# A change to a kernel

A Trainium2 kernel in raw Bass. Each change is traced through the code before it is run; then its result is given, and at the end why.

## The inputs

From the reference program:

~~~python
D_MODEL = 1024
BATCH = 1
SEQ = 256
DEPTH = 2
D_MIX = D_MODEL
D_MLSTM = D_MIX // 2
D_SB = D_MIX - D_MLSTM
H_MLSTM = 4
DH_MLSTM = D_MLSTM // H_MLSTM
H_SB = 8
DH_SB = D_SB // H_SB
CONV_K = 4
MLSTM_CHUNK = 64
SB_BLOCK = 128
P_IN = 4 * D_MLSTM + 2 * H_MLSTM + 3 * D_SB
D_FF_DENSE = 2752
N_EXPERTS = 8
TOP_K = 2
D_FF_EXPERT = 3584
N_DENSE_LAYERS = (DEPTH + 1) // 2
N_MOE_LAYERS = DEPTH // 2
EPS = 1e-6
M_INIT = -1e30
kernel_name = 'hybrid_mlstm_stickbreak_moe'
_drawn_inputs = setup_inputs
def setup_inputs(seed: int = 0) -> dict:
    key = jax.random.key(seed)
    ks = jax.random.split(key, 20)
    f32 = jnp.float32
    nrm = lambda k, shape, fan_in: jax.random.normal(k, shape, f32) * (fan_in ** -0.5)
    return {
        'x': jax.random.normal(ks[0], (BATCH, SEQ, D_MODEL), f32),
        'norm_mix_g': 1.0 + 0.02 * jax.random.normal(ks[1], (DEPTH, D_MODEL), f32),
        'w_in': nrm(ks[2], (DEPTH, D_MODEL, P_IN), D_MODEL),
        'b_igate': 0.1 * jax.random.normal(ks[3], (DEPTH, H_MLSTM), f32),
        'b_fgate': 3.0 + 3.0 * jax.random.uniform(ks[4], (DEPTH, H_MLSTM), f32),
        'conv_w': nrm(ks[5], (DEPTH, CONV_K, 2 * D_MLSTM), CONV_K),
        'conv_b': 0.02 * jax.random.normal(ks[6], (DEPTH, 2 * D_MLSTM), f32),
        'g_mlstm': 1.0 + 0.02 * jax.random.normal(ks[7], (DEPTH, D_MLSTM), f32),
        'g_sb': 1.0 + 0.02 * jax.random.normal(ks[8], (DEPTH, D_SB), f32),
        'w_out': nrm(ks[9], (DEPTH, D_MIX, D_MODEL), D_MIX),
        'norm_ffn_g': 1.0 + 0.02 * jax.random.normal(ks[10], (DEPTH, D_MODEL), f32),
        'ffn_w_gate': nrm(ks[11], (N_DENSE_LAYERS, D_MODEL, D_FF_DENSE), D_MODEL),
        'ffn_w_up': nrm(ks[12], (N_DENSE_LAYERS, D_MODEL, D_FF_DENSE), D_MODEL),
        'ffn_w_down': nrm(ks[13], (N_DENSE_LAYERS, D_FF_DENSE, D_MODEL), D_FF_DENSE),
        'w_router': nrm(ks[14], (N_MOE_LAYERS, D_MODEL, N_EXPERTS), D_MODEL),
        'moe_w_gate': nrm(ks[15], (N_MOE_LAYERS, N_EXPERTS, D_MODEL, D_FF_EXPERT), D_MODEL),
        'moe_w_up': nrm(ks[16], (N_MOE_LAYERS, N_EXPERTS, D_MODEL, D_FF_EXPERT), D_MODEL),
        'moe_w_down': nrm(ks[17], (N_MOE_LAYERS, N_EXPERTS, D_FF_EXPERT, D_MODEL), D_FF_EXPERT),
        'norm_final_g': 1.0 + 0.02 * jax.random.normal(ks[18], (D_MODEL,), f32),
    }
def setup_inputs(seed=0):
    import zlib
    import numpy as np
    out = dict(_drawn_inputs(seed))
    spreads = {}
    factors = {'b_igate': 38.205,
     'conv_b': 3.439,
     'g_mlstm': 2.902,
     'norm_final_g': 8.381,
     'g_sb': 3.972,
     'norm_ffn_g': 3.289}
    for name, (base, spread) in spreads.items():
        noise = np.random.default_rng([zlib.crc32(name.encode()), seed]).standard_normal(out[name].shape)
        drawn = base * np.exp(spread * noise) if base else spread * noise
        out[name] = __import__('jax').numpy.asarray(drawn.astype(out[name].dtype))
    for name, factor in factors.items():
        out[name] = (out[name] * factor).astype(out[name].dtype)
    return out
~~~

## The kernel

This version passes the check below. Parts that the changes do not touch are left out, as marked.

~~~python
from contextlib import ExitStack
import concourse.bass as bass
from concourse import mybir
F32 = mybir.dt.float32
F32R = mybir.dt.float32r
BF16 = mybir.dt.bfloat16
I32 = mybir.dt.int32
U32 = mybir.dt.uint32
ALU = mybir.AluOpType
ACT = mybir.ActivationFunctionType
AX = mybir.AxisListType
P = 128
TT = 2
D = 1024
KC = D // P
# ... lines 16 to 23 left out
F_DENSE = 2752
F_EXPERT = 3584
E = 8
FB = 512
NEG = -1e30
EPS = 1e-6
NRAW = 6
NSPLIT = 3
PIECE = 2048
QS, KS, VS, QM, KM, VM, OM = range(7)
BLOCKS = 7
FIRST_COLUMN = [SBC, SBC + 512, SBC + 1024, 0, DM, 2 * DM, 3 * DM]
OUT_PIECES = (2, 3, 0, 1)
MIX_PIECES = 2 * BLOCKS + 4
DENSE_FULL = F_DENSE // FB
TAIL = F_DENSE - DENSE_FULL * FB
FFN_PIECES = 6 * DENSE_FULL + 3
EB = F_EXPERT // FB
JOB_PIECES = 6 * EB
MIX_BASE = [0, MIX_PIECES + FFN_PIECES]
FFN_BASE = MIX_PIECES
# ... lines 45 to 52 left out
def gate_piece(f, half):
    return half if f == 0 else 4 + 6 * (f - 1) + half
def down_piece(f, half, blocks):
    return 8 + 6 * f + half if f < blocks - 1 else 6 * blocks - 2 + half
class Loop:
    def __init__(self):
        self.reg, self.per = None, {}
    def at(self, kind, value):
        return value if self.reg is None else self.reg * self.per[kind] + value
DUMP = E * P
def trunk(nc, x, w_in, b_igate, b_fgate, conv_w, conv_b, g_mlstm, g_sb, w_out,
# ... lines 64 to 68 left out
    with ExitStack() as ctx:
        def sb(name, shape, dt=F32):
            return ctx.enter_context(nc.sbuf_tensor(name, shape, dt))
        def sem(name):
            return ctx.enter_context(nc.semaphore(name))
        raw = sb("raw", [P, NRAW, PIECE])
        whi = sb("whi", [P, NSPLIT, PIECE], F32R)
        wlo = sb("wlo", [P, NSPLIT, PIECE], F32R)
# ... lines 77 to 79 left out
        xT_hi = sb("xT_hi", [P, KC, TT * P], F32R)
        xT_lo = sb("xT_lo", [P, KC, TT * P], F32R)
        with nc.sbuf_tensor("shift", [P, HM, 384], F32) as shift:
            pass
        hid_hi = sb("hid_hi", [P, 2, 1024], F32R)
        hid_lo = sb("hid_lo", [P, 2, 1024], F32R)
# ... lines 86 to 89 left out
        more = sb("more", [P, 1664])
# ... lines 91 to 97 left out
        ident = sb("ident", [P, P])
        ident_b = sb("ident_b", [P, P], BF16)
        zero_b = sb("zero_b", [P, P], BF16)
# ... lines 101 to 123 left out
        rstd = sb("rstd", [P, 2])
# ... lines 125 to 139 left out
        ps = ctx.enter_context(nc.psum_tensor("ps", [P, 8, 512], F32))
# ... lines 141 to 151 left out
        silu = scratch[:, 0:1024]
        prod = scratch[:, 1024:2048]
# ... lines 154 to 162 left out
        def token_scale(v):
            return rb[:].rearrange("p (o t) -> p o t", o=1).to_broadcast([P, v, TT * P])
# ... lines 165 to 175 left out
        arrived = [sem(f"arrived{i}") for i in range(NRAW)]
        hi_ready = sem("hi_ready")
        lo_ready = sem("lo_ready")
        piece_used = sem("piece_used")
# ... lines 180 to 190 left out
        gT_in = sem("gT_in")
        hT_ps = sem("hT_ps")
        hT_hi_ready = sem("hT_hi_ready")
        hT_ready = sem("hT_ready")
# ... lines 195 to 202 stand in the diff
        gain_in = [sem("gain_in0"), sem("gain_in1")]
        eps_ready = sem("eps_ready")
        consts = sem("consts")
# ... lines 206 to 215 left out
        rstd_ready = sem("rstd_ready")
# ... lines 217 to 256 left out
        sil_ready = sem("sil_ready")
        prod_ready = sem("prod_ready")
        hid_hi_ready = sem("hid_hi_ready")
        hid_ready = sem("hid_ready")
# ... lines 261 to 301 left out
        block = ctx.enter_context(nc.Block())
        Y_ROUTE, Y_FINAL = 8, 10
        MIX_SEAM, FFN_SEAM, ROUTE_SEAM = (0, 2), 1, 3
        PER_JOB = {"piece": JOB_PIECES, "block": EB, "job": 1, "tile": TT, "half": 2, "stored": 16,
                   "part": 2 * TT}
        @block.sync
        def _(sp):
            loop = Loop()
            def load(i, parts):
                if loop.reg is not None or i >= NRAW:
                    sp.wait_ge(lo_ready, loop.at("piece", i - NRAW + 1))
                for place, src in parts:
                    sp.dma_start(place, src).then_inc(arrived[i % NRAW], 16)
# ... lines 315 to 337 left out
            def first_rows_of(i, part, to):
                sp.dma_start(raw[:, i, PIECE // 2 * part:PIECE // 2 * (part + 1)]
# ... lines 340 to 342 left out
                             .rearrange("(k p) n -> p k n", p=P)).then_inc(to, 16)
# ... lines 344 to 352 left out
            wg, wu, wd = ffn_w_gate[0], ffn_w_up[0], ffn_w_down[0]
            for half in range(2):
                cols(n + half, wg, half, 0)
            for half in range(2):
                cols(n + 2 + half, wu, half, 0)
            with sp.Fori(0, DENSE_FULL - 1) as r:
                loop.reg, loop.per = r, {"piece": 6}
                for half in range(2):
                    cols(n + 4 + half, wg, half, (r + 1) * FB)
                for half in range(2):
                    cols(n + 6 + half, wu, half, (r + 1) * FB)
                for half in range(2):
                    two_rows(n + 8 + half, wd, r * FB + 256 * half)
# ... lines 366 to 374 stand in the diff
                n += 1
            v = raw[:, n % NRAW, :].rearrange("p (k n) -> p k n", k=2)
            load(n, [(v[:, 0], wd[c0:c0 + P, :]), (v[:, 1], wd[F_DENSE - P:, :])])
            mixer(1)
            def job(e, next_rows=False):
# ... lines 380 to 382 left out
                for f in range(EB):
                    for w, o in ((moe_w_gate, 0), (moe_w_up, 2)):
                        for half in range(2):
                            cols(n + gate_piece(f, half) + o, expert(w), half, f * FB)
# ... lines 387 to 411 left out
            for t in range(TT):
                for c in range(2):
# ... lines 414 to 417 left out
                    cs = slice(512 * c, 512 * c + 512)
                    sp.dma_start(out[0, t * P:(t + 1) * P, cs], y[:, t, cs]).then_inc(stored, 16)
            sp.wait_ge(stored, 16 * 2 * TT)
        @block.gpsimd
        def _(pool):
# ... lines 423 to 426 left out
            pool.memset(zero_b[:], 0.0).then_inc(zero_ready, 1)
# ... lines 428 to 588 left out
        def _(act):
            loop = Loop()
            done = [0]
# ... lines 592 to 596 left out
            def split(i):
                act.wait_ge(arrived[i % NRAW], arrival(i, loop))
                if loop.reg is not None or i >= NSPLIT:
                    act.wait_ge(piece_used, loop.at("piece", i - NSPLIT + 1))
                act.activation(whi[:, i % NSPLIT, :], raw[:, i % NRAW, :], ACT.Copy
                               ).then_inc(hi_ready, 1)
            def split_upto(i):
                while done[0] <= i:
                    split(done[0])
                    done[0] += 1
            def tables(name):
                act.preload_act_table_set(name)
            def square(u, m):
# ... lines 610 to 619 left out
                cs = slice(512 * c, 512 * c + 512)
# ... lines 621 to 630 left out
            def hT_copy(s, half, to, upto=KC):
                act.wait_ge(hT_ps, 4 * (s - 1) + 2 * half + TT)
                for c in range(min(4, upto - 4 * half)):
                    k = 4 * half + c
                    if s == FFN_SEAM and k == 2 * OUT_PIECES[3]:
                        act.wait_ge(piece_used, MIX_BASE[0] + MIX_PIECES)
# ... lines 637 to 643 stand in the diff
                    act.wait_ge(xT_ps, 2 * q + t + 1)
                    act.activation(xT_hi[:, 4 * half:4 * half + 4, t * P:(t + 1) * P],
                                   ps[:, bank + t, :].rearrange("p (c t) -> p c t", t=P), ACT.Copy
                                   ).then_inc(xT_hi_ready, 1)
            def seam(s):
                square(s, 0)
                square(s, 1)
                hT_copy(s, 0, xT_hi)
# ... lines 652 to 656 left out
            def mixer(l):
                n, q, s = MIX_BASE[l], 2 * l, MIX_SEAM[l]
                if l == 0:
                    def xT_high(k0, k1):
                        for k in range(k0, k1):
                            act.activation(xT_hi[:, k, :], xT_f[:, k, :], ACT.Copy,
                                           scale=gT[:, s, k:k + 1]).then_inc(hT_hi_ready, 1)
                    def high_part(i, c0, c1, ready):
                        act.activation(whi[:, i, c0:c1], raw[:, i, c0:c1], ACT.Copy).then_inc(ready, 1)
# ... lines 666 to 685 left out
                    act.activation(wif_hi[:], wif[:], ACT.Copy).then_inc(wif_hi_ready, 1)
# ... lines 687 to 765 left out
                for b in range(BLOCKS):
                    for half in range(2):
# ... lines 768 to 785 left out
                        if i == 11:
                            tables("silu_and_others")
                            for g in range(2):
                                act.wait_ge(conv_done, 4 * l + 2 * g + 2)
                                act.activation(qkc[:, 4 * g:4 * g + 4, :], qkc[:, 4 * g:4 * g + 4, :],
                                               ACT.Silu).then_inc(silu_done, 1)
# ... lines 792 to 812 left out
                split_upto(n + 2 * BLOCKS + 3)
                xT_copy_half(q + 1, 0, 0)
                split_upto(n + 2 * BLOCKS + 4)
                split_upto(n + 2 * BLOCKS + 5)
# ... lines 817 to 819 left out
            tables("sqrt_and_others")
            act.wait_ge(eps_ready, 1)
            mixer(0)
# ... lines 823 to 862 stand in the diff
            square(s, 1)
            hT_copy(s, 0, xT_f)
            square(s, 2)
# ... lines 866 to 869 left out
            split_upto(MOE_BASE + 2)
# ... lines 871 to 875 left out
            def gathered(o):
                for half in range(2):
                    act.wait_ge(xg_ps, loop.at("half", 2 * o + half + 1))
                    act.activation(xT_hi[:, 4 * half:4 * half + 4, 0:P],
                                   ps[:, 2 + half, :].rearrange("p (c t) -> p c t", t=P),
                                   ACT.Copy).then_inc(xg_hi_ready, 1)
            def scatter_matrix():
                act.wait_ge(scatT_ps, loop.at("job", 2 - E))
                act.activation(scatT[:], ps[:, 6, 0:256].rearrange("p (t c) -> p t c", t=TT),
                               ACT.Copy).then_inc(scatT_ready, 1)
            def e_silu(i, f):
                act.wait_ge(piece_used, loop.at("piece", n + i + 1))
                act.activation(silu[:, 0:512], ps[:, 2 * (f % 2), :], ACT.Silu).then_inc(e_sil, 1)
            def hid_high(f):
                act.wait_ge(e_hidT, loop.at("block", f + 1))
                if f >= 2:
                    act.wait_ge(piece_used, loop.at("piece", n + down_piece(f - 2, 1, EB) + 1))
                act.activation(hid_hi[:, f % 2, 0:512], ps[:, 4 + f % 2, :], ACT.Copy
                               ).then_inc(e_hid_hi, 1)
            def rest_of_job(then_next):
                for i in range(4, JOB_PIECES + (4 if then_next else 0)):
# ... lines 897 to 902 left out
                    for f in range(1, EB):
                        if i == gate_piece(f, 1):
                            hid_high(f - 1)
                            act.wait_ge(e_prod, loop.at("block", f))
# ... lines 907 to 909 left out
                    if i == JOB_PIECES - 1:
                        for c in range(2):
                            if c == 0:
                                act.wait_ge(o_sum, loop.at("job", 1))
                            else:
                                act.wait_ge(piece_used, loop.at("piece", n + JOB_PIECES))
# ... lines 916 to 968 left out
        def _(dve):
            loop = Loop()
            done = [0]
# ... lines 972 to 981 left out
            def split(i):
                dve.wait_ge(hi_ready, loop.at("piece", i + 1))
                dve.tensor_tensor(wlo[:, i % NSPLIT, :], raw[:, i % NRAW, :],
                                  whi[:, i % NSPLIT, :].bitcast(F32), ALU.subtract).then_inc(lo_ready, 1)
            def split_upto(i):
                while done[0] <= i:
                    split(done[0])
                    done[0] += 1
            gains_in = {1: 32, 4: 32, 5: 48, 6: 48}
            def norm_rows():
                dve.wait_ge(gain_in[0], gains_in[6])
                for t in range(TT):
                    dve.wait_ge(rms_ready, TT * 4 + t + 1)
                    dve.reciprocal(rstd[:, t:t + 1], rms[:, t:t + 1]).then_inc(rstd_ready, 1)
                    dve.wait_ge(rstd_ready, 4 + t + 1)
                    for c in range(2):
                        cs = slice(512 * c, 512 * c + 512)
# ... lines 999 to 1001 left out
            def reciprocals(s):
                dve.wait_ge(rms_ready, TT * (s + 1))
                dve.reciprocal(rstd[:], rms[:]).then_inc(rstd_ready, 1)
                dve.wait_ge(rstd_ready, s + 1)
            def token_diagonal(s):
                reciprocals(s)
                for t in range(TT):
                    dve.tensor_scalar(diag[:, t, :], ident[:], rstd[:, t:t + 1], None, ALU.mult
                                      ).then_inc(diag_ready, 1)
            def hT_rest(s, half):
                for c in range(4):
# ... lines 1013 to 1015 left out
                    dve.scalar_tensor_tensor(xT_lo[:, k, :], turned(s, half, c), gT[:, s, k:k + 1],
                                             xT_hi[:, k, :].bitcast(F32), ALU.mult, ALU.subtract
                                             ).then_inc(hT_ready, 1)
            def seam(s, used, first_piece):
# ... lines 1020 to 1026 stand in the diff
                    dve.wait_ge(xT_hi_ready, 2 * q + t + 1)
                    v = slice(4 * half, 4 * half + 4), slice(t * P, (t + 1) * P)
                    dve.tensor_tensor(xT_lo[:, v[0], v[1]],
                                      ps[:, bank + t, :].rearrange("p (c t) -> p c t", t=P),
                                      xT_hi[:, v[0], v[1]].bitcast(F32), ALU.subtract
                                      ).then_inc(xT_ready, 1)
# ... lines 1033 to 1039 stand in the diff
                    def xT_low(k0, k1):
                        for k in range(k0, k1):
                            dve.wait_ge(hT_hi_ready, k + 1)
                            dve.scalar_tensor_tensor(xT_lo[:, k, :], xT_f[:, k, :], gT[:, s, k:k + 1],
                                                     xT_hi[:, k, :].bitcast(F32), ALU.mult,
                                                     ALU.subtract).then_inc(hT_ready, 1)
                    def low_part(i, c0, c1, ready):
                        dve.tensor_tensor(wlo[:, i, c0:c1], raw[:, i, c0:c1],
                                          whi[:, i, c0:c1].bitcast(F32), ALU.subtract
# ... lines 1049 to 1065 left out
                    done[0] = 2
                    split_upto(n + 2)
                    dve.wait_ge(wif_hi_ready, 1)
                    dve.tensor_tensor(wif_lo[:], wif[:], wif_hi[:].bitcast(F32), ALU.subtract
                                      ).then_inc(wif_ready, 1)
                    dve.wait_ge(ident_ready, 1)
                    token_diagonal(s)
                    dve.wait_ge(consts, CONSTS)
                else:
# ... lines 1075 to 1081 stand in the diff
                        ins = dve.scalar_tensor_tensor(qsT[:], bank, DHS ** -0.5, token_scale(4),
                                                       ALU.mult, ALU.mult)
                    else:
                        g = b - QM
                        to = ksT[:] if b == KS else qkp[:, 4 * g:4 * g + 4, 3:259]
                        ins = dve.tensor_tensor(to, bank, token_scale(4), ALU.mult)
                    ins.then_inc(cols_out, 1)
                def convolve(g, part):
# ... lines 1090 to 1228 left out
            def add_row(used, s, m):
                if m < 3:
                    dve.wait_ge(sums_out, 3 * (s - 1) + m + 1)
                else:
                    dve.wait_ge(piece_used, used)
                c, t = m // TT, m % TT
                part = h[:, t, 512 * c:512 * c + 512]
                dve.tensor_tensor(part, part, ps[:, 4 + 2 * t + c, :], ALU.add).then_inc(h_ready, 1)
            def add_rows(used, s):
                for m in range(4):
                    if m == 3:
                        hT_rest(s, 0)
# ... lines 1241 to 1295 stand in the diff
                if part == 0:
                    dve.wait_ge(hi_ready, i + 1)
                c = slice(PIECE // 2 * part, PIECE // 2 * (part + 1))
                ins = dve.tensor_tensor(wlo[:, i % NSPLIT, c], raw[:, i % NRAW, c],
                                        whi[:, i % NSPLIT, c].bitcast(F32), ALU.subtract)
                if part == 0:
# ... lines 1302 to 1312 left out
            for k in range(ROUTE_ACT, KC):
                dve.tensor_scalar(xT_f[:, k, :], turned(s, 1, k - 4), gT[:, s, k:k + 1], None, ALU.mult
                                  ).then_inc(hT_ready, 1)
# ... lines 1316 to 1474 left out
        def _(pe):
            loop = Loop()
            def passes(acc, x_hi, x_lo, w_hi, w_lo, start, stop, weights_move):
                for m, (a, b) in enumerate(((x_hi, w_hi), (x_lo, w_hi), (x_hi, w_lo))):
                    lhs, rhs = (a, b) if weights_move else (b, a)
                    ins = pe.matmul(acc, lhs, rhs, start=start and m == 0, stop=stop and m == 2,
                                    skip_group_check=True)
                return ins
            def piece(i, k):
                pe.wait_ge(lo_ready, loop.at("piece", i + 1))
                return (whi[:, i % NSPLIT, :].rearrange("p (k n) -> p k n", k=k),
                        wlo[:, i % NSPLIT, :].rearrange("p (k n) -> p k n", k=k))
            def keep_busy(n, bank):
                for _ in range(n):
                    pe.matmul(ps[:, bank, 0:P], zero_b[:], zero_b[:], start=True, stop=True,
                              skip_group_check=True)
            def transpose_y(tiles, half, t, bank):
                pe.wait_ge(y_ready, tiles + t + 1)
                for c in range(4):
                    c0 = 512 * half + c * P
# ... lines 1495 to 1497 left out
            def transpose_h(s, half, t):
                pe.wait_ge(h_ready, 4 * (s - 1) + 2 * half + t + 1)
                if half == 1 and s < ROUTE_SEAM:
                    pe.wait_ge(hT_ready, 8 * s + 4)
                for c in range(4):
                    c0 = 512 * half + c * P
                    ins = pe.transpose(turned(s, half, c)[:, t * P:(t + 1) * P], h[:, t, c0:c0 + P],
                                       ident[:])
                ins.then_inc(hT_ps, 1)
            def first_columns_out(i, half, s):
                if i > 1:
                    pe.wait_ge(lo_ready, i + 1)
                hi, lo = (v[:, i % NSPLIT, :].rearrange("p (k n) -> p k n", k=4) for v in (whi, wlo))
                for two in range(2):
                    both = (2 * two, 2 * two + 1)
                    order = [(c, k) for c in range(4) for k in both]
                    if i == 0:
                        order = [(c, k) for k in both for c in range(4)]
                    if i == 1:
                        pe.wait_ge((second_lo, lo_ready)[two], (1, 2)[two])
                    for c, k in order:
                        acc = ps[:, c // 2, 256 * (c % 2):256 * (c % 2) + 256]
                        kk = 4 * half + k
                        if c == 0:
                            pe.wait_ge(hT_ready, 8 * s + kk + 1)
                            if i == 0:
                                pe.wait_ge(*((first_lo, k + 1) if k < 3 else (lo_ready, 1)))
                        ins = passes(acc, xT_hi[:, kk, :], xT_lo[:, kk, :],
                                     hi[:, k, c * P:(c + 1) * P], lo[:, k, c * P:(c + 1) * P],
                                     start=half == 0 and k == 0 and c % 2 == 0,
                                     stop=half == 1 and k == 3, weights_move=False)
                    if half == 0 and two == 0 and s:
                        for t in range(TT):
                            transpose_h(s, 1, t)
                ins.then_inc(piece_used, 1)
# ... lines 1533 to 1539 stand in the diff
                ins.then_inc(rb_ps, 1)
            def pair_sums(l, p):
                if p == 3:
                    pe.wait_ge(softp_ready, 4 * l + p + 1)
# ... lines 1544 to 1548 left out
                for a in range(2):
                    z = ps[:, 4 + a, :]
                    if p == 3:
                        later, all_ = tri_neg[:].bitcast(F32), neg1[:].bitcast(F32)
                        pe.matmul(z[:, 0:256], later, softp[:, a, 0:256], start=False, stop=False,
                                  skip_group_check=True)
                        pe.matmul(z[:, P:256], all_, softp[:, a, 256:384], start=False, stop=True,
                                  skip_group_check=True)
                        ins = pe.matmul(z[:, 256:384], later, softp[:, a, 256:384], start=False,
                                        stop=True, skip_group_check=True)
                    else:
                        for part, v in enumerate((soft_hi, soft_lo)):
                            pe.matmul(z[:, 0:384], tri_neg[:], v[:, a, :], start=False, stop=False,
                                      skip_group_check=True)
# ... lines 1563 to 1565 left out
            def columns_out(i, half, bank, between=None):
                hi, lo = piece(i, 4)
                for c in range(4):
                    acc = ps[:, bank + c // 2, 256 * (c % 2):256 * (c % 2) + 256]
                    for k in range(4):
                        kk = 4 * half + k
                        ins = passes(acc, xT_hi[:, kk, :], xT_lo[:, kk, :],
                                     hi[:, k, c * P:(c + 1) * P], lo[:, k, c * P:(c + 1) * P],
                                     start=half == 0 and k == 0 and c % 2 == 0,
                                     stop=half == 1 and k == 3, weights_move=False)
                    if c == 1 and between is not None:
                        pair_sums(*between)
                ins.then_inc(piece_used, 1)
            def tokens_out(i, half, bank, between=None):
                hi, lo = piece(i, 4)
                for t in range(TT):
                    s = slice(t * P, (t + 1) * P)
                    for k in range(4):
                        kk = 4 * half + k
                        ins = passes(ps[:, bank + t, :], xT_hi[:, kk, s], xT_lo[:, kk, s],
                                     hi[:, k, :], lo[:, k, :], start=half == 0 and k == 0,
                                     stop=half == 1 and k == 3, weights_move=True)
                    if t == 0 and between is not None:
                        pair_sums(*between)
                ins.then_inc(piece_used, 1)
            def two_rows_out(i, hi_of, lo_of, first, last, chunks=(0, 1), tiles=(0, 1), seam=None):
                hi, lo = piece(i, 2)
                order = [(t, c) for t in tiles for c in range(2)]
                if last:
                    order = [(t, c) for c in range(2) for t in tiles]
                for m, (t, c) in enumerate(order):
                    s = slice(c * 512, (c + 1) * 512)
                    for kk in chunks:
                        ins = passes(ps[:, 4 + 2 * t + c, :], hi_of(kk, t), lo_of(kk, t),
                                     hi[:, kk, s], lo[:, kk, s], start=first and kk == 0,
                                     stop=last and kk == 1, weights_move=True)
                    if last and m < 3:
                        ins.then_inc(sums_out, 1)
                    if last and m in (1, 2):
                        transpose_h(seam, 0, m - 1)
                if 1 in chunks and 1 in tiles:
                    ins.then_inc(piece_used, 1)
            def mixer(l):
# ... lines 1609 to 1667 left out
                def pair_values(p):
# ... lines 1669 to 1673 left out
                    for a in range(2):
# ... lines 1675 to 1678 left out
                        pe.matmul(ps[:, 7, o1], aT[:, a, P:256], vs[:, 0, s], start=True, stop=False,
                                  skip_group_check=True)
# ... lines 1681 to 1714 left out
                def out_rows(i, chunks=(0, 1), tiles=(0, 1)):
                    c0 = 2 * OUT_PIECES[i]
                    two_rows_out(n + 2 * BLOCKS + i,
                                 lambda kk, t: xT_hi[:, c0 + kk, t * P:(t + 1) * P],
                                 lambda kk, t: xT_lo[:, c0 + kk, t * P:(t + 1) * P],
                                 first=i == 0, last=i == 3, chunks=chunks, tiles=tiles, seam=s + 1)
# ... lines 1721 to 1738 left out
                out_rows(3)
            pe.wait_ge(zero_ready, 1)
            keep_busy(BEFORE_X, 6)
# ... lines 1742 to 1808 stand in the diff
                if m in (1, 2):
                    transpose_h(MIX_SEAM[1], 0, m - 1)
            ins.then_inc(piece_used, 1)
            mixer(1)
            s = ROUTE_SEAM
            def logits(k):
                if k < ROUTE_ACT:
                    pe.wait_ge(hT_hi_ready, 8 * s + k + 1)
                else:
                    pe.wait_ge(hT_ready, 8 * s + k - ROUTE_ACT + 1)
                for t in range(TT):
                    ins = pe.matmul(ps[:, 4 + 2 * t, 0:WIDE], xT_f[:, k, t * P:(t + 1) * P],
                                    wr[:, E * k:E * k + WIDE], start=k == 0, stop=k == KC - 1,
                                    skip_group_check=True)
# ... lines 1823 to 1831 left out
            logits(KC - 1).then_inc(route_ps, 1)
# ... lines 1833 to 1836 left out
            pe.matmul(ps[:, 5, 8:16], ones_b[:], ch[:, 0], start=True, stop=False,
                      skip_group_check=True)
            pe.matmul(ps[:, 5, 8:16], tri[:], ch[:, 1], start=False, stop=True, skip_group_check=True)
            for t in range(TT):
                ins = pe.matmul(ps[:, 5, 16:24], ones_b[:], ch[:, t], start=t == 0, stop=t == 1,
                                skip_group_check=True)
# ... lines 1843 to 1845 left out
            def gather(o, first=False):
                if o:
                    pe.wait_ge(x_slots_in, loop.at("stored", 16))
                else:
                    pe.wait_ge(slots_ready, TT if loop.reg is None else loop.at("tile", 6 - 2 * E))
                for c in range(KC):
# ... lines 1852 to 1854 left out
                    to = first_rows(c) if first else ps[:, 2 + c // 4, P * (c % 4):P * (c % 4) + P]
# ... lines 1856 to 1907 left out
            def scatter():
                for c in range(2):
                    pe.wait_ge(o_ready, loop.at("half", c + 3 - 2 * E))
                    for t in range(TT):
                        bank = ps[:, 2 + 2 * t + c, :]
                        pe.matmul(bank, scatT[:, t, :], o_hi[:, c, :], start=True, stop=False,
                                  skip_group_check=True)
# ... lines 1915 to 1923 left out
            def rest_of_job(then_next):
                for f in range(1, EB):
                    if f >= 2:
                        pe.wait_ge(e_prod, loop.at("block", f - 1))
# ... lines 1928 to 1954 left out
            with pe.Fori(E, JOBS) as j:
                with pe.If(j < jobs):
                    loop.reg = j
                    pe.wait_ge(job_done, loop.at("job", 1))
                    start_of_job()
# ... lines 1960 to 1966 stand in the diff
        'w_out', 'norm_ffn_g', 'ffn_w_gate', 'ffn_w_up', 'ffn_w_down', 'w_router', 'moe_w_gate',
        'moe_w_up', 'moe_w_down', 'norm_final_g']
def kernel(**inputs):
# ... lines 1970 to 1997 left out
~~~

## The check

Each version is built for the chip and then run in the instruction-level simulator with its race detector on. The run must end, and the outputs must be finite and agree with the reference within bounds. A version can fail by a data race, a semaphore race, a deadlock, NaN or inf, wrong values, a read of memory that it has not written, or a refusal by the build. The simulator fills memory that was never written with NaN and refuses most reads of bytes that still belong to an earlier tile. The race detector takes semaphore waits and drains, with what follows from them, as order. Queue order serves between TensorE's matmuls and transposes, except in the row-tile case below; on another engine it does not order a compute instruction's write after an earlier compute instruction's read, whatever the distance. It also counts as data races, when nothing orders them, two engines on one PSUM bank and 32-partition quadrant, reads included; two matmuls from different row tiles of one tiling mode into one bank and quadrant; and two Pool instructions in which different Q7 cores both read or both write the same 16 partitions, the cores being counted from each operand's start partition. A wait on an engine's compute instruction covers its earlier compute instructions. Most reads of SBUF or PSUM bytes last written under another tensor's name are refused, padding included.

## Change 1, to the kernel above

~~~diff
--- before.py
+++ after.py
@@ -195,8 +195,9 @@
         diag_ready = sem("diag_ready")
         rb_ps = sem("rb_ps")
         rb_ready = sem("rb_ready")
-        scaled = sem("scaled")
-        up_scaled = sem("up_scaled")
+        dense_hidT = sem("dense_hidT")
+        tail_zeros = sem("tail_zeros")
+        tail_prod = sem("tail_prod")
         xg_first = sem("xg_first")
         xg_first_hi = sem("xg_first_hi")
         exp_summed = sem("exp_summed")
@@ -366,9 +367,11 @@
             loop.reg = None
             n += 6 * DENSE_FULL - 2
             c0 = DENSE_FULL * FB
-            for w in (wg, wu):
-                v = raw[:, n % NRAW, 0:KC * TAIL].rearrange("p (k n) -> p k n", k=KC)
-                load(n, [(v, w[:, c0:].rearrange("(k p) n -> p k n", p=P))])
+            for half in range(2):
+                v = raw[:, n % NRAW, 0:8 * TAIL].rearrange("p (k n) -> p k n", k=4)
+                load(n, [(v[:, :, TAIL * m:TAIL * m + TAIL],
+                          w[half * 512:(half + 1) * 512, c0:].rearrange("(k p) n -> p k n", p=P))
+                         for m, w in enumerate((wg, wu))])
                 n += 1
             for half in range(2):
                 two_rows(n, wd, c0 - FB + 256 * half)
@@ -637,7 +640,7 @@
                     act.activation(to[:, k, :], turned(s, half, c), ACT.Copy,
                                    scale=gT[:, s, k:k + 1]).then_inc(hT_hi_ready, 1)
             def rb_copy(s):
-                act.wait_ge(rb_ps, s + 1)
+                act.wait_ge(rb_ps, s // 2 + 1)
                 act.activation(rb[:], ps[:, 5, 0:256], ACT.Copy).then_inc(rb_ready, 1)
             def xT_copy_half(q, half, bank):
                 for t in range(TT):
@@ -823,40 +826,42 @@
             seam(FFN_SEAM)
             split_upto(FFN_BASE + 2)
             tables("silu_and_others")
-            def gate_silu(f, width=1024):
-                act.wait_ge(scaled, loop.at("block", f + 1))
-                act.activation(silu[:, 0:width], silu[:, 0:width], ACT.Silu).then_inc(sil_ready, 1)
-            def hid_high_dense(f, width=1024):
-                act.wait_ge(prod_ready, loop.at("block", f + 1))
-                act.activation(hid_hi[:, f % 2, 0:width], prod[:, 0:width], ACT.Copy
-                               ).then_inc(hid_hi_ready, 1)
+            def gate_silu(f, last_piece, width=512):
+                act.wait_ge(piece_used, last_piece)
+                if f == 0:
+                    act.wait_ge(rstd_ready, FFN_SEAM + 1)
+                else:
+                    act.wait_ge(prod_ready, loop.at("half", TT * f))
+                for t in range(TT):
+                    act.activation(silu[:, 512 * t:512 * t + width], ps[:, t, 0:width], ACT.Silu,
+                                   scale=rstd[:, t:t + 1]).then_inc(sil_ready, 1)
+            def hid_high_dense(f, width=512):
+                for t in range(TT):
+                    act.wait_ge(dense_hidT, loop.at("half", TT * f + t + 1))
+                    act.activation(hid_hi[:, f % 2, 512 * t:512 * t + width], ps[:, 2 + t, 0:width],
+                                   ACT.Copy).then_inc(hid_hi_ready, 1)
             n = FFN_BASE
             for i in range(4):
-                if i == 1:
-                    rb_copy(FFN_SEAM)
                 split_upto(n + i + 3)
                 if i == 1:
-                    gate_silu(0)
-            hid_high_dense(0)
-            with act.Fori(0, (DENSE_FULL - 1) // 2) as r:
-                loop.reg, loop.per = r, {"piece": 12, "block": 2}
-                for f in (1, 2):
-                    for i in range(6):
-                        split(n + 4 + 6 * (f - 1) + i + 3)
-                        if i == 1:
-                            gate_silu(f)
-                        if i == 3:
-                            hid_high_dense(f)
-            loop.reg = None
-            done[0] = n + 4 + 24 + 3
+                    gate_silu(0, n + 2)
+            for f in range(1, DENSE_FULL):
+                for i in range(6):
+                    split_upto(n + 4 + 6 * (f - 1) + i + 3)
+                    if i == 0:
+                        hid_high_dense(f - 1)
+                    if i == 1:
+                        gate_silu(f, n + gate_piece(f, 1) + 1)
             n += 6 * DENSE_FULL - 2
             for i in range(4):
                 split_upto(n + i + 3)
                 if i == 0:
-                    gate_silu(DENSE_FULL, 512)
+                    hid_high_dense(DENSE_FULL - 1)
+                if i == 1:
+                    gate_silu(DENSE_FULL, n + 2, TAIL)
                     tables("sqrt_and_others")
-                if i == 1:
-                    hid_high_dense(DENSE_FULL, 512)
+                if i == 2:
+                    hid_high_dense(DENSE_FULL, 2 * P)
             mixer(1)
             s = ROUTE_SEAM
             square(s, 0)
@@ -1020,7 +1025,10 @@
                 add_rows(used, s)
                 split_upto(first_piece + 1)
                 hT_rest(s, 1)
-                token_diagonal(s)
+                if s == FFN_SEAM:
+                    reciprocals(s)
+                else:
+                    token_diagonal(s)
                 split_upto(first_piece + 2)
             def xT_rest_half(q, half, bank):
                 for t in range(TT):
@@ -1033,7 +1041,7 @@
             def mixer(l):
                 n, q, s = MIX_BASE[l], 2 * l, MIX_SEAM[l]
                 if l:
-                    dve.wait_ge(hid_ready, DENSE_FULL + 1)
+                    dve.wait_ge(hid_ready, TT * (DENSE_FULL + 1))
                 dve.memset(qkp[:, :, 0:3], 0.0).then_inc(dve_step, 1)
                 steps[0] += 1
                 if l == 0:
@@ -1075,7 +1083,7 @@
                     seam(s, n, n)
                 def evacuate(b):
                     dve.wait_ge(piece_used, n + 2 * b + 2)
-                    dve.wait_ge(rb_ready, s + 1)
+                    dve.wait_ge(rb_ready, l + 1)
                     bank = ps[:, 2 * (b % 2):2 * (b % 2) + 2, :].rearrange(
                         "p b (c t) -> p (b c) t", t=256)
                     if b == QS:
@@ -1241,55 +1249,55 @@
                     add_row(used, s, m)
             mixer(0)
             seam(FFN_SEAM, FFN_BASE, FFN_BASE)
-            def gate_scale(f, width=1024):
-                dve.wait_ge(piece_used, loop.at("piece", FFN_BASE + gate_piece(f, 1) + 1)
-                            if f < DENSE_FULL else FFN_BASE + 6 * DENSE_FULL - 1)
-                if f == 0:
-                    dve.wait_ge(rb_ready, FFN_SEAM + 1)
-                else:
-                    dve.wait_ge(prod_ready, loop.at("block", f))
-                dve.tensor_tensor(silu[:, 0:width].rearrange("p (c t) -> p c t", t=256),
-                                  ps[:, 0:width // 512, :].rearrange("p b (c t) -> p (b c) t", t=256),
-                                  token_scale(width // 256), ALU.mult).then_inc(scaled, 1)
-            def hidden(f, width=1024):
-                dve.wait_ge(piece_used, loop.at("piece", FFN_BASE + gate_piece(f, 1) + 3)
-                            if f < DENSE_FULL else FFN_BASE + 6 * DENSE_FULL)
-                dve.tensor_tensor(prod[:, 0:width].rearrange("p (c t) -> p c t", t=256),
-                                  ps[:, 2:2 + width // 512, :].rearrange("p b (c t) -> p (b c) t",
-                                                                         t=256),
-                                  token_scale(width // 256), ALU.mult).then_inc(up_scaled, 1)
-                dve.wait_ge(up_scaled, loop.at("block", f + 1))
-                dve.wait_ge(sil_ready, loop.at("block", f + 1))
-                dve.tensor_tensor(prod[:, 0:width], silu[:, 0:width], prod[:, 0:width], ALU.mult
-                                  ).then_inc(prod_ready, 1)
-                dve.wait_ge(hid_hi_ready, loop.at("block", f + 1))
-                dve.tensor_tensor(hid_lo[:, f % 2, 0:width], prod[:, 0:width],
-                                  hid_hi[:, f % 2, 0:width].bitcast(F32), ALU.subtract
-                                  ).then_inc(hid_ready, 1)
+            def hidden(f):
+                dve.wait_ge(piece_used, loop.at("piece", FFN_BASE + gate_piece(f, 1) + 3))
+                for t in range(TT):
+                    v = slice(512 * t, 512 * t + 512)
+                    dve.wait_ge(sil_ready, loop.at("half", TT * f + t + 1))
+                    dve.scalar_tensor_tensor(prod[:, v], ps[:, 2 + t, :], rstd[:, t:t + 1], silu[:, v],
+                                             ALU.mult, ALU.mult).then_inc(prod_ready, 1)
+            def hid_low_dense(f, width=512):
+                for t in range(TT):
+                    dve.wait_ge(hid_hi_ready, loop.at("half", TT * f + t + 1))
+                    v = slice(512 * t, 512 * t + width)
+                    dve.tensor_tensor(hid_lo[:, f % 2, v], ps[:, 2 + t, 0:width],
+                                      hid_hi[:, f % 2, v].bitcast(F32), ALU.subtract
+                                      ).then_inc(hid_ready, 1)
+            def tail_hidden():
+                for t in range(TT):
+                    dve.memset(prod[:, 512 * t + P:512 * t + TAIL], 0.0).then_inc(tail_zeros, 1)
+                for t in range(TT):
+                    dve.wait_ge(sil_ready, TT * DENSE_FULL + t + 1)
+                    dve.wait_ge(tail_zeros, TT)
+                    for c0, c1, to in ((0, P, 0), (P, TAIL, TAIL)):
+                        ins = dve.scalar_tensor_tensor(
+                            prod[:, 512 * t + to:512 * t + to + c1 - c0], ps[:, t, TAIL + c0:TAIL + c1],
+                            rstd[:, t:t + 1], silu[:, 512 * t + c0:512 * t + c1], ALU.mult, ALU.mult)
+                        ins.then_inc(tail_prod, 1)
             n = FFN_BASE
             for i in range(4):
-                if i == 1:
-                    gate_scale(0)
                 split_upto(n + i + 3)
             hidden(0)
             with dve.Fori(0, (DENSE_FULL - 1) // 2) as r:
-                loop.reg, loop.per = r, {"piece": 12, "block": 2}
+                loop.reg, loop.per = r, {"piece": 12, "half": 2 * TT}
                 for f in (1, 2):
                     for i in range(6):
-                        if i == 1:
-                            gate_scale(f)
                         split(n + 4 + 6 * (f - 1) + i + 3)
+                        if i == 0:
+                            hid_low_dense(f - 1)
                         if i == 3:
                             hidden(f)
             loop.reg = None
             done[0] = n + 4 + 24 + 3
             n += 6 * DENSE_FULL - 2
             for i in range(3):
+                split_upto(n + i + 3)
                 if i == 0:
-                    gate_scale(DENSE_FULL, 512)
-                split_upto(n + i + 3)
+                    hid_low_dense(DENSE_FULL - 1)
                 if i == 1:
-                    hidden(DENSE_FULL, 512)
+                    dve.wait_ge(piece_used, n + 2)
+                    tail_hidden()
+            hid_low_dense(DENSE_FULL, 2 * P)
             mixer(1)
             s = ROUTE_SEAM
             def split_half(i, part):
@@ -1533,7 +1541,7 @@
             def token_scales(s):
                 if s == 0:
                     pe.wait_ge(consts, CONSTS)
-                pe.wait_ge(diag_ready, TT * (s + 1))
+                pe.wait_ge(diag_ready, TT * (s // 2 + 1))
                 for t in range(TT):
                     ins = pe.matmul(ps[:, 5, t * P:(t + 1) * P], ones[:, 0:P], diag[:, t, :], start=True,
                                     stop=True, skip_group_check=True)
@@ -1742,67 +1750,90 @@
             pe.wait_ge(ident_ready, 1)
             mixer(0)
             n = FFN_BASE
+            def first_tokens_out(i, half, s):
+                hi, lo = piece(i, 4)
+                for two in range(2):
+                    for t, k in ((t, 2 * two + j) for t in range(TT) for j in range(2)):
+                        kk = 4 * half + k
+                        ts = slice(t * P, (t + 1) * P)
+                        if t == 0:
+                            pe.wait_ge(hT_ready, 8 * s + kk + 1)
+                        ins = passes(ps[:, t, :], xT_hi[:, kk, ts], xT_lo[:, kk, ts],
+                                     hi[:, k, :], lo[:, k, :], start=half == 0 and k == 0,
+                                     stop=half == 1 and k == 3, weights_move=True)
+                    if half == 0 and two == 0:
+                        for t in range(TT):
+                            transpose_h(s, 1, t)
+                ins.then_inc(piece_used, 1)
+            def hid_transposes(f, chunks=4):
+                for t in range(TT):
+                    if f < DENSE_FULL:
+                        pe.wait_ge(prod_ready, TT * f + t + 1)
+                    else:
+                        pe.wait_ge(tail_prod, 2 * t + 2)
+                        pe.wait_ge(hid_ready, TT * f)
+                    for c in range(chunks):
+                        ins = pe.transpose(ps[:, 2 + t, c * P:(c + 1) * P],
+                                           prod[:, 512 * t + c * P:512 * t + (c + 1) * P], ident[:])
+                    ins.then_inc(dense_hidT, 1)
             def gate_up(f):
                 i = n + gate_piece(f, 0)
-                if f:
-                    pe.wait_ge(scaled, loop.at("block", f))
                 for half in range(2):
                     if f == 0:
-                        first_columns_out(i + half, half, FFN_SEAM)
+                        first_tokens_out(i + half, half, FFN_SEAM)
+                        continue
+                    if half == 0:
+                        pe.wait_ge(sil_ready, TT * f)
                     else:
-                        columns_out(i + half, half, 0)
-                if f == 0:
-                    token_scales(FFN_SEAM)
-                else:
-                    pe.wait_ge(up_scaled, loop.at("block", f))
+                        hid_transposes(f - 1)
+                    tokens_out(i + half, half, 0)
+                if f:
+                    pe.wait_ge(hid_ready, TT * f)
                 for half in range(2):
-                    columns_out(i + 2 + half, half, 2)
-            def down(i, f):
-                pe.wait_ge(hid_ready, loop.at("block", f + 1))
+                    tokens_out(i + 2 + half, half, 2)
+            def down(i, f, between=None):
+                pe.wait_ge(hid_ready, TT * (f + 1))
                 for half in range(2):
                     def part(v):
-                        hv = v[:, f % 2, :].rearrange("p (k t) -> p k t", k=4)
-                        return lambda kk, t: hv[:, 2 * half + kk, t * P:(t + 1) * P]
-                    two_rows_out(i + half, part(hid_hi), part(hid_lo), first=False, last=False)
+                        hv = v[:, f % 2, :].rearrange("p (t k c) -> p t k c", t=TT, k=4)
+                        return lambda kk, t: hv[:, t, 2 * half + kk, :]
+                    two_rows_out(i + half, part(hid_hi), part(hid_lo), first=f == 0 and half == 0,
+                                 last=False)
+                    if half == 0 and between is not None:
+                        between()
             gate_up(0)
-            pe.wait_ge(rb_ready, FFN_SEAM + 1)
-            for b in range(4, 8):
-                for c in range(4):
-                    pe.matmul(ps[:, b, c * P:(c + 1) * P], zero_b[:], zero_b[:], start=c == 0,
-                              stop=False, skip_group_check=True)
-            with pe.Fori(0, (DENSE_FULL - 1) // 2) as r:
-                loop.reg, loop.per = r, {"piece": 12, "block": 2}
-                for f in (1, 2):
-                    gate_up(f)
-                    down(n + 8 + 6 * (f - 1), f - 1)
-            loop.reg = None
+            for f in range(1, DENSE_FULL):
+                gate_up(f)
+                down(n + down_piece(f - 1, 0, DENSE_FULL + 1), f - 1)
             n += 6 * DENSE_FULL - 2
-            for m in range(2):
-                pe.wait_ge((scaled, up_scaled)[m], DENSE_FULL)
+            pe.wait_ge(sil_ready, TT * DENSE_FULL)
+            for half in range(2):
+                if half:
+                    hid_transposes(DENSE_FULL - 1)
                 pe.wait_ge(lo_ready, n + 1)
-                hi = whi[:, n % NSPLIT, 0:KC * TAIL].rearrange("p (k n) -> p k n", k=KC)
-                lo = wlo[:, n % NSPLIT, 0:KC * TAIL].rearrange("p (k n) -> p k n", k=KC)
-                for c in range(2):
-                    s = slice(64 * c, 64 * c + P)
-                    for k in range(KC):
-                        ins = passes(ps[:, 2 * m, 256 * c:256 * c + 256], xT_hi[:, k, :],
-                                     xT_lo[:, k, :], hi[:, k, s], lo[:, k, s], start=k == 0,
-                                     stop=k == KC - 1, weights_move=False)
+                hi, lo = (v[:, n % NSPLIT, 0:8 * TAIL].rearrange("p (k n) -> p k n", k=4)
+                          for v in (whi, wlo))
+                for t in range(TT):
+                    ts = slice(t * P, (t + 1) * P)
+                    for k in range(4):
+                        kk = 4 * half + k
+                        ins = passes(ps[:, t, 0:2 * TAIL], xT_hi[:, kk, ts], xT_lo[:, kk, ts],
+                                     hi[:, k, :], lo[:, k, :], start=half == 0 and k == 0,
+                                     stop=half == 1 and k == 3, weights_move=True)
                 ins.then_inc(piece_used, 1)
                 n += 1
-            down(n, DENSE_FULL - 1)
+            down(n, DENSE_FULL - 1, lambda: hid_transposes(DENSE_FULL, 2))
             n += 2
-            pe.wait_ge(hid_ready, DENSE_FULL + 1)
+            pe.wait_ge(hid_ready, TT * (DENSE_FULL + 1))
             hi, lo = piece(n, 2)
-            hv = [v[:, DENSE_FULL % 2, 0:512].rearrange("p (k t) -> p k t", k=2)
+            hv = [v[:, DENSE_FULL % 2, :].rearrange("p (t k c) -> p t k c", t=TT, k=4)
                   for v in (hid_hi, hid_lo)]
             for m in range(4):
                 c, t = m // TT, m % TT
-                ts = slice(t * P, (t + 1) * P)
                 cs = slice(c * 512, (c + 1) * 512)
-                for kk, k0 in ((0, 0), (1, 64)):
-                    ins = passes(ps[:, 4 + 2 * t + c, :], hv[0][k0:, kk, ts], hv[1][k0:, kk, ts],
-                                 hi[k0:, kk, cs], lo[k0:, kk, cs], start=False, stop=kk == 1,
+                for kk in range(2):
+                    ins = passes(ps[:, 4 + 2 * t + c, :], hv[0][:, t, kk, :], hv[1][:, t, kk, :],
+                                 hi[:, kk, cs], lo[:, kk, cs], start=False, stop=kk == 1,
                                  weights_move=True)
                 if m < 3:
                     ins.then_inc(sums_out, 1)
@@ -1960,7 +1991,7 @@
                     rest_of_job(then_next=False)
 def arrival(i, loop):
     last = FFN_BASE + FFN_PIECES - 1
-    more = 16 if i >= last and (i - last) % NRAW == 0 else 0
+    more = 16 * sum(i >= d and (i - d) % NRAW == 0 for d in (last - 4, last - 3, last))
     n = 16 * (i // NRAW + 1) + more
     return n if loop.reg is None else loop.reg * (16 * (loop.per["piece"] // NRAW)) + n
 _INS = ['x', 'w_in', 'b_igate', 'b_fgate', 'conv_w', 'conv_b', 'g_mlstm', 'g_sb',
~~~

### Trace

1. The hunks in order.
- Semaphores: `scaled` and `up_scaled` go; `dense_hidT`, `tail_zeros` and `tail_prod` come.
- SP: the two tail pieces become K-halves holding gate and up side by side, two DMAs each.
- ACT: the `rb_copy` count becomes `s // 2 + 1`. The gate silu reads banks 0-1 with `scale=rstd`, `hid_high_dense` reads banks 2-3, and the Fori is unrolled.
- DVE: the FFN seam calls `reciprocals` only. `hid_ready` and `rb_ready` counts change. `hidden` is rewritten, and `hid_low_dense` and `tail_hidden` are new.
- PE: `diag_ready` count; token-major gate/up; transposes of `prod` into banks 2-3; `hid` laid out (t k c); the zero matmuls on banks 4-7 go; the tail is rewritten.
- `arrival`: extra 16 for three pieces.

2. Arrivals. DENSE_FULL = 5, TAIL = 192, FFN_PIECES = 33, FFN_BASE = 18, `last` = 50. On SP, n = 18 + 28 = 46, so tail pieces are 46 and 47, down pieces 48 and 49, the last 50. `last - 4` = 46 and `last - 3` = 47 match. Their slots are 4, 5 and 2, all distinct, so each slot gains one extra 16 from its own piece on. 8·192 = 1536 columns fit in 2048. With k=4 a row is 384 wide, gate at 0:192 and up at 192:384, each source 512 rows by 192. The rest of the slot holds older weights, already written.

3. Counts without the FFN token scale. `diag_ready` gets 2 at s=0 and 4 at s=2; PE waits 2·(s//2+1) = 2 and 4. `rb_ps` is 1 then 2; `rb_ready` is waited at l+1 = 1 and 2. `rstd_ready` still rises once per seam, since `reciprocals(s)` still runs at s=1. Whether the left-out route lines use any of these counts cannot be seen.

4. The removed `token_scales(FFN_SEAM)` held PE until DVE had finished `hT_rest`. Can up piece 20 now write banks 2-3 while the turned h is still read there? `first_tokens_out` half 1 waits `hT_ready, 8 * s + kk + 1` for kk = 4..7, up to 16. The last `hT_rest` is therefore done, and each of those DVE operations follows the ACT copy that it subtracts. Piece 20 comes after, so this order holds without the scale.

5. Start flags. In `first_tokens_out` each bank t is started at half 0, k 0 and covers 512 columns. For banks 4-7, `first=f == 0 and half == 0` gives start at kk 0, once per (t, c), each bank separate. Their last DVE readers are the `add_rows` reads, which precede `hidden(0)` on DVE, and `down(0)` waits `hid_ready` 2. An add onto stale data does not happen.

6. First trips. ACT i=0 splits 21 (piece_used 19), i=1 splits 22 (piece_used 20), then `gate_silu(0, 20)` waits `rstd_ready` 2. DVE issues that after `hT_rest`, which needs only transposes that PE issues inside piece 18. i=2 and i=3 split 23 and 24. DVE splits to 24, then `hidden(0)` waits piece_used 18+1+3 = 22 and sil_ready 1, 2. PE does 22 (sil_ready 2), then `hid_transposes(0)` on prod_ready 1, 2, then 23. ACT splits 25 on piece_used 23, which is piece 22 and comes before the transposes, then takes dense_hidT 1, 2. DVE splits 25, then `hid_low_dense(0)`. PE waits hid_ready 2 and does 24, 25, then down pieces 26, 27. Nothing waits in a circle.

7. Last trip, r=1, f=2 on DVE is block 4. piece_used is 12 + 18 + 11 + 3 = 44, and gate/up pieces 40..43 make 44. `sil_ready` is 4 + 4 + t + 1 = 9, 10, and block 4 gives exactly those. `hid_low_dense(f - 1)` has parity 1 for block 3, the same as ACT's unrolled `f % 2`. ACT has no register, so `at` returns the plain value, and its absolute f fits.

8. Slot reuse. `silu` is rewritten after `prod_ready` 2f. `prod` is rewritten by `hidden(f)` after DVE waited `hid_hi_ready` of block f-1, which follows `dense_hidT`, so PE's reads are finished. Banks 0-1 are overwritten after `sil_ready` 2f; banks 2-3 after `hid_ready` 2f. Transposes into bank 2+t wait `prod_ready` 2f+t+1, posted by the very instruction that read that bank. `hid_hi[f % 2]` is written after transposes that PE issues later than `down(f-2)`. ACT reads bank 2 before DVE does (`hid_hi_ready`), by then being on bank 3: no shared bank at any instant.

9. First write of `silu` has moved from DVE to ACT. Could older scratch readers still be active? ACT waits `rstd_ready` 2, which covers DVE's earlier instructions, and piece_used 20 covers PE's. Whether Pool uses scratch stands in left-out lines.

10. Tail progress. ACT has split up to 48 when the loop ends, and DVE also (36 + 12). PE waits sil_ready 10, lo_ready 47, does 46, transposes block 4, does 47. ACT splits 49 on piece_used 47, takes dense_hidT 9, 10, splits 50 on 48, then `gate_silu(5, 48, 192)`. DVE: split 49, `hid_low_dense(4)`, split 50, `tail_hidden`. PE does 48, then transposes block 5 on tail_prod 2 and 4. ACT splits 51 on piece_used 49, posted before those transposes. It takes dense_hidT 11, 12; DVE splits 51 and posts hid_ready 11, 12. PE does 49, then 50. Progress is complete.

11. Tail memory and values. Zeros go to columns 128:192 of each 512 block, after `hid_low_dense(4)` has closed PE's read of `prod`. The products go to 0:128 and 192:256, from up columns 192:320 and 320:384 and silu 0:128 and 128:192. Chunk 1 transposed has zeros on partitions 0-63 and hidden 128..191 on 64-127. The weight half is rows 2624..2751, whose partitions 64-127 are rows 2688..2751 = 2560 + 128 on. This matches, with every column of 0:256 written. DVE reads bank t only after ACT's silu of t.

12. `rstd` overwrite at seam 2. ACT's scale reads lie before its seam-2 squares, and DVE waits `rms_ready`. DVE's own reads are closed by the chain tail_prod, dense_hidT, hid_hi_ready, which it has waited. `qkp` memset in mixer(1) waits hid_ready 12, the full count.

13. Operands. `scalar_tensor_tensor` has one PSUM input, a [P,1] SBUF scalar and one SBUF input, all from partition 0. The transposes are fp32 with unit step; the widest matmul is 512 columns, one bank. ACT and DVE read PSUM and write SBUF. Layout (t k c) makes `hv[:, t, 2*half+kk, :]` hidden-by-token, the rows of the down piece. rstd scales gate before silu and up afterward, per token partition, which equals the old rb scale.

14. Weighing. No fault was met. The riskiest new access is PE's read of `prod` against DVE's next write; `dve.wait_ge(hid_hi_ready, ...)` in `hid_low_dense` closes it. The remaining risk lies in left-out lines that might count on changed semaphores. The forecast is a pass.

Verdict before the run: it passes the check (chance of passing: 88 in 100).

### Result

The version passed the check.

## Why change 1 passed

A near version failed with a semaphore race:

~~~text
SemaphoreRace: Activation (I-1627) waits for semaphore $104 arrived4 >= 128, which can be met by SP (I-153) (incremented it to 128) and also by SP (I-154) (incremented it to 144): on hardware the wait may pass after either.
~~~

From that version to this one:

~~~diff
--- before.py
+++ after.py
@@ -846,15 +846,11 @@
                 if i == 1:
                     gate_silu(0, n + 2)
-            with act.Fori(0, (DENSE_FULL - 1) // 2) as r:
-                loop.reg, loop.per = r, {"piece": 12, "half": 2 * TT}
-                for f in (1, 2):
-                    for i in range(6):
-                        split(n + 4 + 6 * (f - 1) + i + 3)
-                        if i == 0:
-                            hid_high_dense(f - 1)
-                        if i == 1:
-                            gate_silu(f, loop.at("piece", n + gate_piece(f, 1) + 1))
-            loop.reg = None
-            done[0] = n + 4 + 24 + 3
+            for f in range(1, DENSE_FULL):
+                for i in range(6):
+                    split_upto(n + 4 + 6 * (f - 1) + i + 3)
+                    if i == 0:
+                        hid_high_dense(f - 1)
+                    if i == 1:
+                        gate_silu(f, n + gate_piece(f, 1) + 1)
             n += 6 * DENSE_FULL - 2
             for i in range(4):
~~~

The place that could most easily have broken is ACT's wait for tail pieces 46 and 47. Each is now filled by two DMAs (gate and up columns) on one `arrived` semaphore, 32 instead of 16.

`arrival` adds the extra 16 by testing the piece number it is given. The near version split these pieces inside `act.Fori`. There piece 46 is reached at r = 1 through base i = 34, so the test `i >= d` is false: 16·(34//6 + 1) + 32 = 128. That is the message's `arrived4 >= 128`, while the two SP increments bring the semaphore to 128 and 144. Piece 47, base 35, falls short in the same way on `arrived5`.

In this version `for f in range(1, DENSE_FULL)` with `split_upto` passes the real number and leaves `loop.reg` None: 16·8 + 16 = 144, both DMAs.

DVE keeps its Fori, but its `split` waits `hi_ready`, one increment per piece, so it inherits ACT's order.

The deciding rule, that on a semaphore raised by DMAs an increment which a `>=` wait did not count must be ordered after the wait or after the increments that it counted, lies behind the message. The Trainium skill's page on DMA bandwidth and descriptors adds that DMAs in flight sharing a semaphore can fill each other's count. What the near version would do on a chip is not run.

The trace in hindsight. The forecast was right, but the deciding point was only half reached. Step 2 matched pieces 46, 47 and 50 with `arrival` and their slots, yet never computed a wait value (144 for 46). Step 7 noted that ACT "has no register", but used it for block counts and parity. No step says that pieces 46 and 47 are split in block 4's trip, so a register loop would have missed the extra 16.

Steps 3 and 9 left the route lines and any scratch use by Pool unseen; step 14 repeats that doubt. The pass settles these for the simulator only.

To carry over. When a piece gains a second DMA on a shared semaphore, compute the wait value of that piece in every engine that waits on it, especially if a register loop reaches it through a smaller base index than its real number.
